# RG-LRU block: finer squares/factor pipeline between ScalarE and VectorE, regrouped activations, and an earlier slot for modulation section 9

A Trainium2 kernel in raw Bass, reviewed for correctness before it was run.

## The reference

~~~python
import jax, jax.numpy as jnp
from jax import lax
import numpy as np
D_MODEL = 1024
BATCH = 1
SEQ = 512
DEPTH = 2
GRID_W = 64
CTX_LEN = 256
N_MIXERS = 2
GLA_HEADS = 4
GLA_DK = D_MODEL // 2
GLA_DV = D_MODEL
GLA_HEAD_K = GLA_DK // GLA_HEADS
GLA_HEAD_V = GLA_DV // GLA_HEADS
GLA_GATE_RANK = 16
GLA_TAU = 16.0
GLA_CHUNK = 64
LRU_WIDTH = D_MODEL
LRU_BLOCKS = 4
LRU_BLOCK = LRU_WIDTH // LRU_BLOCKS
LRU_C = 8.0
CONV_W = 4
CONV_LEFT = 2
FFN_HIDDEN = -(-8 * D_MODEL // (3 * 256)) * 256
EPS = 1e-6
kernel_name = "hybrid_gla_rglru_prefix_dit"
def rmsnorm(x, g):
    xf = x.astype(jnp.float32)
    y = xf * lax.rsqrt(jnp.mean(xf * xf, axis=-1, keepdims=True) + EPS)
    return (y * g.astype(jnp.float32)).astype(x.dtype)
def swiglu(h, w1, w3, w2):
    return (jax.nn.silu(h @ w1) * (h @ w3)) @ w2
def _heads(t, n):
    B, L, F = t.shape
    return t.reshape(B, L, n, F // n).transpose(0, 2, 1, 3)
def _flip_if(t, rev, axis):
    return jnp.flip(t, axis=axis) if rev else t
def gla_chunked(q, k, v, log_a, s0):
    B, H, L, dk = q.shape
    dv = v.shape[-1]
    C = GLA_CHUNK
    N = L // C
    q = q.reshape(B, H, N, C, dk)
    k = k.reshape(B, H, N, C, dk)
    v = v.reshape(B, H, N, C, dv)
    b = jnp.cumsum(log_a.reshape(B, H, N, C, dk), axis=3)
    b_last = b[:, :, :, -1:, :]
    q_dec = q * jnp.exp(b)
    k_inv = k * jnp.exp(-b)
    k_to_end = k * jnp.exp(b_last - b)
    mask = jnp.tril(jnp.ones((C, C), dtype=bool))
    att = jnp.where(mask, jnp.einsum('bhnik,bhnjk->bhnij', q_dec, k_inv), 0.0)
    o_intra = jnp.einsum('bhnij,bhnjv->bhniv', att, v)
    u = jnp.einsum('bhnck,bhncv->bhnkv', k_to_end, v)
    decay = jnp.exp(b_last[:, :, :, 0, :])
    def step(s, inp):
        d, uu = inp
        return d[..., None] * s + uu, s
    s_final, s_prev = lax.scan(step, s0, (jnp.moveaxis(decay, 2, 0), jnp.moveaxis(u, 2, 0)))
    s_prev = jnp.moveaxis(s_prev, 0, 2)
    o_inter = jnp.einsum('bhnck,bhnkv->bhncv', q_dec, s_prev)
    return (o_intra + o_inter).reshape(B, H, L, dv), s_final
def gla_mixer(h_c, h_l, w_in, gw1, gw2, gb, hn_g, w_out, need_ctx):
    f32 = jnp.float32
    B = h_l.shape[0]
    def project(h):
        z = h @ w_in
        q, k, v, g = jnp.split(z, [GLA_DK, 2 * GLA_DK, 2 * GLA_DK + GLA_DV], axis=-1)
        q = _heads(q, GLA_HEADS).astype(f32) * (GLA_HEAD_K ** -0.5)
        return q, _heads(k, GLA_HEADS).astype(f32), _heads(v, GLA_HEADS).astype(f32), g
    def log_gate(h, d):
        z = (h @ gw1[d]) @ gw2[d] + gb[d]
        return _heads(jax.nn.log_sigmoid(z.astype(f32)) / GLA_TAU, GLA_HEADS)
    qc, kc, vc, gc = project(h_c)
    ql, kl, vl, gl = project(h_l)
    s0 = jnp.zeros((B, GLA_HEADS, GLA_HEAD_K, GLA_HEAD_V), f32)
    outs_c, outs_l = [], []
    for d in range(2):
        rev = d == 1
        oc, s_ctx = gla_chunked(_flip_if(qc, rev, 2), _flip_if(kc, rev, 2), _flip_if(vc, rev, 2),
                                _flip_if(log_gate(h_c, d), rev, 2), s0)
        ol, _ = gla_chunked(_flip_if(ql, rev, 2), _flip_if(kl, rev, 2), _flip_if(vl, rev, 2),
                            _flip_if(log_gate(h_l, d), rev, 2), s_ctx)
        outs_c.append(_flip_if(oc, rev, 2))
        outs_l.append(_flip_if(ol, rev, 2))
    def finish(o, g, h):
        Bh, H, L, dv = o.shape
        o = rmsnorm(o, hn_g).transpose(0, 2, 1, 3).reshape(Bh, L, H * dv)
        return ((o * jax.nn.silu(g.astype(f32))) @ w_out).astype(h.dtype)
    y_l = finish(outs_l[0] + outs_l[1], gl, h_l)
    y_c = finish(outs_c[0] + outs_c[1], gc, h_c) if need_ctx else None
    return y_c, y_l
def conv_centred(u, w, b):
    L = u.shape[1]
    up = jnp.pad(u, ((0, 0), (CONV_LEFT, CONV_W - 1 - CONV_LEFT), (0, 0)))
    y = b
    for j in range(CONV_W):
        y = y + up[:, j:j + L, :] * w[j]
    return y
def rglru_coeffs(u, wa, ba, wx, bx, lam):
    B, L, W = u.shape
    ub = u.reshape(B, L, LRU_BLOCKS, LRU_BLOCK)
    r = jax.nn.sigmoid(jnp.einsum('blgi,gij->blgj', ub, wa).reshape(B, L, W) + ba)
    i = jax.nn.sigmoid(jnp.einsum('blgi,gij->blgj', ub, wx).reshape(B, L, W) + bx)
    log_a = -LRU_C * r * jax.nn.softplus(-lam.astype(jnp.float32))
    a = jnp.exp(log_a)
    return a, jnp.sqrt(-jnp.expm1(2.0 * log_a)) * (i * u)
def linear_scan(a, b, h0):
    b = b.at[:, 0].add(a[:, 0] * h0)
    def comb(left, right):
        a1, b1 = left
        a2, b2 = right
        return a1 * a2, a2 * b1 + b2
    _, h = lax.associative_scan(comb, (a, b), axis=1)
    return h
def rglru_mixer(h_c, h_l, w_in, conv_w, conv_b, ga_w, ga_b, gx_w, gx_b, lam, w_out, need_ctx):
    f32 = jnp.float32
    B = h_l.shape[0]
    def branches(h):
        z = h @ w_in
        y, u = jnp.split(z, 2, axis=-1)
        return jax.nn.gelu(y.astype(f32)), conv_centred(u, conv_w, conv_b).astype(f32)
    yc, uc = branches(h_c)
    yl, ul = branches(h_l)
    h0 = jnp.zeros((B, LRU_WIDTH), f32)
    hs_c, hs_l = [], []
    for d in range(2):
        rev = d == 1
        a, b = rglru_coeffs(_flip_if(uc, rev, 1), ga_w[d], ga_b[d], gx_w[d], gx_b[d], lam[d])
        hc = linear_scan(a, b, h0)
        a, b = rglru_coeffs(_flip_if(ul, rev, 1), ga_w[d], ga_b[d], gx_w[d], gx_b[d], lam[d])
        hl = linear_scan(a, b, hc[:, -1])
        hs_c.append(_flip_if(hc, rev, 1))
        hs_l.append(_flip_if(hl, rev, 1))
    y_l = (((hs_l[0] + hs_l[1]) * yl) @ w_out).astype(h_l.dtype)
    y_c = (((hs_c[0] + hs_c[1]) * yc) @ w_out).astype(h_c.dtype) if need_ctx else None
    return y_c, y_l
def setup_inputs(seed: int = 0) -> dict:
    key = jax.random.key(seed)
    ks = list(jax.random.split(key, 32))
    n_gla = (DEPTH + 1) // 2
    n_lru = DEPTH // 2
    D = D_MODEL
    nrm = lambda k, shape, s: jax.random.normal(k, shape, jnp.float32) * s
    u_a = jax.random.uniform(ks[21], (n_lru, 2, LRU_WIDTH), jnp.float32, 0.9, 0.999)
    s_root = u_a ** (1.0 / LRU_C)
    return {
        'x': nrm(ks[0], (BATCH, SEQ, D), 1.0),
        'c': nrm(ks[1], (BATCH, D), 1.0),
        'ctx': nrm(ks[2], (BATCH, CTX_LEN, D), 1.0),
        'c_ctx': nrm(ks[3], (D,), 1.0),
        'norm_mix_g': 1.0 + nrm(ks[4], (DEPTH, D), 0.1),
        'norm_ffn_g': 1.0 + nrm(ks[5], (DEPTH, D), 0.1),
        'w_mod': nrm(ks[6], (DEPTH, D, 6 * D), D ** -0.5),
        'b_mod': nrm(ks[7], (DEPTH, 6 * D), 0.02),
        'gla_w_in': nrm(ks[8], (n_gla, D, 2 * GLA_DK + 2 * GLA_DV), D ** -0.5),
        'gla_gate_w1': nrm(ks[9], (n_gla, 2, D, GLA_GATE_RANK), D ** -0.5),
        'gla_gate_w2': nrm(ks[10], (n_gla, 2, GLA_GATE_RANK, GLA_DK), GLA_GATE_RANK ** -0.5),
        'gla_gate_b': nrm(ks[11], (n_gla, 2, GLA_DK), 0.5),
        'gla_head_norm_g': 1.0 + nrm(ks[12], (n_gla, GLA_HEAD_V), 0.1),
        'gla_w_out': nrm(ks[13], (n_gla, GLA_DV, D), GLA_DV ** -0.5),
        'lru_w_in': nrm(ks[14], (n_lru, D, 2 * LRU_WIDTH), D ** -0.5),
        'lru_conv_w': nrm(ks[15], (n_lru, CONV_W, LRU_WIDTH), CONV_W ** -0.5),
        'lru_conv_b': nrm(ks[16], (n_lru, LRU_WIDTH), 0.02),
        'lru_gate_a_w': nrm(ks[17], (n_lru, 2, LRU_BLOCKS, LRU_BLOCK, LRU_BLOCK), LRU_BLOCK ** -0.5),
        'lru_gate_a_b': nrm(ks[18], (n_lru, 2, LRU_WIDTH), 0.1),
        'lru_gate_x_w': nrm(ks[19], (n_lru, 2, LRU_BLOCKS, LRU_BLOCK, LRU_BLOCK), LRU_BLOCK ** -0.5),
        'lru_gate_x_b': nrm(ks[20], (n_lru, 2, LRU_WIDTH), 0.1),
        'lru_lambda': jnp.log(s_root) - jnp.log1p(-s_root),
        'lru_w_out': nrm(ks[22], (n_lru, LRU_WIDTH, D), LRU_WIDTH ** -0.5),
        'ffn_w1': nrm(ks[23], (DEPTH, D, FFN_HIDDEN), D ** -0.5),
        'ffn_w3': nrm(ks[24], (DEPTH, D, FFN_HIDDEN), D ** -0.5),
        'ffn_w2': nrm(ks[25], (DEPTH, FFN_HIDDEN, D), FFN_HIDDEN ** -0.5),
        'final_norm_g': 1.0 + nrm(ks[26], (D,), 0.1),
    }
def reference(x, c, ctx, c_ctx, norm_mix_g, norm_ffn_g, w_mod, b_mod,
              gla_w_in, gla_gate_w1, gla_gate_w2, gla_gate_b, gla_head_norm_g, gla_w_out,
              lru_w_in, lru_conv_w, lru_conv_b, lru_gate_a_w, lru_gate_a_b, lru_gate_x_w,
              lru_gate_x_b, lru_lambda, lru_w_out, ffn_w1, ffn_w3, ffn_w2, final_norm_g):
    B, S, D = x.shape
    rows = S // GRID_W
    def to_col(t):
        return t.reshape(B, rows, GRID_W, D).transpose(0, 2, 1, 3).reshape(B, S, D)
    def from_col(t):
        return t.reshape(B, GRID_W, rows, D).transpose(0, 2, 1, 3).reshape(B, S, D)
    h_ctx = ctx
    for i in range(DEPTH):
        last = i == DEPTH - 1
        j = i // N_MIXERS
        m_l = (jax.nn.silu(c) @ w_mod[i] + b_mod[i])[:, None, :]
        m_c = (jax.nn.silu(c_ctx) @ w_mod[i] + b_mod[i])[None, None, :]
        sh1, sc1, g1, sh2, sc2, g2 = jnp.split(m_l, 6, axis=-1)
        csh1, csc1, cg1, csh2, csc2, cg2 = jnp.split(m_c, 6, axis=-1)
        a_l = rmsnorm(x, norm_mix_g[i]) * (1.0 + sc1) + sh1
        a_c = rmsnorm(h_ctx, norm_mix_g[i]) * (1.0 + csc1) + csh1
        if i % N_MIXERS == 0:
            y_c, y_l = gla_mixer(a_c, a_l, gla_w_in[j], gla_gate_w1[j], gla_gate_w2[j], gla_gate_b[j],
                                 gla_head_norm_g[j], gla_w_out[j], not last)
        else:
            y_c, y_lc = rglru_mixer(a_c, to_col(a_l), lru_w_in[j], lru_conv_w[j], lru_conv_b[j],
                                    lru_gate_a_w[j], lru_gate_a_b[j], lru_gate_x_w[j], lru_gate_x_b[j],
                                    lru_lambda[j], lru_w_out[j], not last)
            y_l = from_col(y_lc)
        x = x + g1 * y_l
        f_l = rmsnorm(x, norm_ffn_g[i]) * (1.0 + sc2) + sh2
        x = x + g2 * swiglu(f_l, ffn_w1[i], ffn_w3[i], ffn_w2[i])
        if not last:
            h_ctx = h_ctx + cg1 * y_c
            f_c = rmsnorm(h_ctx, norm_ffn_g[i]) * (1.0 + csc2) + csh2
            h_ctx = h_ctx + cg2 * swiglu(f_c, ffn_w1[i], ffn_w3[i], ffn_w2[i])
    return rmsnorm(x, final_norm_g)
_drawn_inputs = setup_inputs
def setup_inputs(seed=0):
    import zlib
    import numpy as np
    out = dict(_drawn_inputs(seed))
    spreads = {}
    factors = {'lru_gate_a_b': 4.921}
    for name, (base, spread) in spreads.items():
        noise = np.random.default_rng([zlib.crc32(name.encode()), seed]).standard_normal(out[name].shape)
        drawn = base * np.exp(spread * noise) if base else spread * noise
        out[name] = __import__('jax').numpy.asarray(drawn.astype(out[name].dtype))
    for name, factor in factors.items():
        out[name] = (out[name] * factor).astype(out[name].dtype)
    return out
~~~

## The kernel before

This version passed the check below.

Parts that the change does not touch are left out, as marked.

~~~python
from contextlib import ExitStack, contextmanager
import concourse.bass as bass
from concourse import mybir
P = 128
F32 = mybir.dt.float32
F32R = mybir.dt.float32r
BF16 = mybir.dt.bfloat16
I32 = mybir.dt.int32
ALU = mybir.AluOpType
ACT = mybir.ActivationFunctionType
LAT, CTX = 512, 256
TOK = LAT + CTX
D = 1024
KT = D // P
HEADS = 4
CHUNK = 64
NCH = TOK // CHUNK
TT = TOK // P
TAU = 16.0
RANK = 16
EPS = 1e-6
GRID_W = 64
ROWS = LAT // GRID_W
FFN = 2816
FT = FFN // P
FFN_PARTS = [(0, 8), (8, 8), (16, 6)]
CONV_W = 4
LRU_C = 8.0
DK_SCALE = float(P) ** -0.5
BOTH = [(0, 0, LAT), (1, LAT, CTX)]
ONLY_LAT = [(0, 0, LAT)]
Q_TURN = 0
Q_STAT = [[4, 58], [0, 0]]
Q_T = 5
Q_HEAD = 6
PER_HEAD = 10
Q_NG = Q_HEAD + HEADS * PER_HEAD
# ... lines 38 to 40 left out
FFN_DUOS = sum(n + 4 for _, n in FFN_PARTS)
Q_STAT[1][0] = Q_FFN0 + FFN_DUOS
Q_LRU = Q_STAT[1][0] + 1
BLOCKS = 4
PER_BLOCK = 6
# ... lines 46 to 48 left out
Q_FINAL = Q_FFN1 + FFN_DUOS
C_GATE1 = 0
C_HEAD = 1
C_G = C_HEAD + 2 * HEADS
C_OUT0 = C_G + 4
C_FFN0 = C_OUT0 + 4
C_LRU = C_FFN0 + FFN_DUOS
C_OUT1 = C_LRU + 4 * BLOCKS
C_FFN1 = C_OUT1 + 4
CHUNKS = C_FFN1 + FFN_DUOS
assert (CHUNKS - 1) % 2 == 0 and (C_OUT1 + 1) % 2 == 0
SEC_FIRST = [1, 0]
SEC_HEAD = 2
V_BMOD, V_NMIX, V_NFFN = 0, 96, 112
V_C, V_GB, V_HN, V_CW, V_CB, V_BA, V_BX, V_LAM, V_END = 0, 16, 24, 26, 58, 66, 82, 98, 114
class Steps:
    def __init__(self, eng, sem):
        self.eng, self.sem, self.base, self.k, self.i, self.per = eng, sem, 0, 0, 0, 0
    def mark(self, ins):
        ins.then_inc(self.sem, 1)
        self.k += 1
    def wait(self):
        self.eng.wait_ge(self.sem, self.base + self.i * self.per + self.k)
    def link(self, ins):
        self.mark(ins)
        self.wait()
    @contextmanager
    def loop(self, n, per):
# ... lines 77 to 82 left out
def build(nc, x, c, ctx_in, c_ctx, norm_mix_g, norm_ffn_g, w_mod, b_mod, gla_w_in, gla_gate_w1, gla_gate_w2,
# ... lines 84 to 86 left out
    with es:
# ... lines 88 to 95 left out
        KB = 1024
        X_AT, A_AT, H_AT = region(24 * KB), region(48 * KB), region(48 * KB)
        W_AT, M_AT, T_AT = region(48 * KB), region(8 * KB), region(24 * KB)
        def small(name, shape, dt=F32):
# ... lines 100 to 102 left out
            return place(name, shape, dt, region(n))
        xres = place("xres", [P, KT, TOK], F32, X_AT)
        a_hi = place("a_hi", [P, KT, TOK], F32R, A_AT)
        a_lo = place("a_lo", [P, KT, TOK], F32R, A_AT + 24 * KB)
# ... lines 107 to 137 left out
        gate = place("gate", [P, 2, TOK], F32, T_AT)
        hid = place("hid", [P, 2, TOK], F32, T_AT + 6 * KB)
        GAP = 2
        UW = LAT + GAP + CTX
        lru_o = place("lru_o", [P, 8, LAT], F32, H_AT)
        lru_y = place("lru_y", [P, 2, LAT], F32, H_AT + 16 * KB)
        gates_r = place("gates_r", [P, 4, 2, TOK], F32, H_AT + 20 * KB)
        U_AT = H_AT + 44 * KB
        u_hi = place("u_hi", [P, 2, TOK], F32R, T_AT)
        u_lo = place("u_lo", [P, 2, TOK], F32R, T_AT + 6 * KB)
        scan_h = [place(f"scan_h{b}", [P, 2, TOK], F32, T_AT + 6 * KB * b) for b in range(2)]
        u_pad = place("u_pad", [P, 2, UW + 4], F32, T_AT + 12 * KB)
        UP_END = T_AT + 12 * KB + 2 * 4 * (UW + 4)
        u_conv = place("u_conv", [P, 2, UW], F32, -(-UP_END // 32) * 32)
        assert UP_END + 32 + 8 * UW <= T_AT + 24 * KB + 1024
        a_squares = xres[:, 0:6, LAT:TOK]
        final_g = place("final_g", [P, D], F32, M_AT)
        y_rows = [place(f"y_rows{b}", [P, D], F32, T_AT + 4 * KB * b) for b in range(4)]
        y_junk = place("y_junk", [P, D], F32, T_AT + 16 * KB)
        region(512)
        ident = small("ident", [P, P])
        ones = small("ones", [P, P])
        mask = small("mask", [P, 2, P])
        resets = small("resets", [P, NCH, CHUNK], BF16)
        vec = small("vec", [P, 2, P])
        cs = small("cs", [P, KT, 2])
        mod = small("mod", [P, 2 * 6, KT, 2])
        gain = small("gain", [P, 4, KT, 2])
        decay = small("decay", [P, 2, NCH])
        lru_c = small("lru_c", [P, 2, 16])
        lw = small("lw", [P, 4, 16])
# ... lines 169 to 171 left out
        duo_psum = [es.enter_context(nc.psum_tensor(f"duo{b}", [P, 3, 512], F32)) for b in range(2)]
        vec_psum = es.enter_context(nc.psum_tensor("vec_psum", [P, 512], F32))
        mod_psum = es.enter_context(nc.psum_tensor("mod_psum", [P, 512], F32))
        def sem(name):
            return es.enter_context(nc.semaphore(name))
# ... lines 177 to 195 left out
        early_hi, early_split = sem("early_hi"), sem("early_split")
        conv_done, u_ready, sig_done, tanh_done, a_sq, factor, root, scanned, lruc_ready = (
            sem("conv_done"), sem("u_ready"), sem("sig_done"), sem("tanh_done"), sem("a_sq"), sem("factor"),
            sem("root"), sem("scanned"), sem("lruc_ready"))
        u_rounded = sem("u_rounded")
# ... lines 201 to 228 left out
        A_READY = {key: KT * n - (6 if n > 4 else 0) for key, n in A_ORDER.items()}
        block = es.enter_context(nc.Block())
        @block.sync
        def _(sp):
# ... lines 233 to 244 left out
            def mod_pieces(u, layer, col, pieces=range(8)):
                v = w_mod[layer].rearrange("(k p) n -> p k n", p=P)
                for p in pieces:
                    sp.wait_ge(mod_used, whole(u) + p + 1)
                    sp.dma_start(mod_ring[p % 2][:], v[:, :, bass.ds(col + p * P, P)]).then_inc(mod_loaded[p % 2], 16)
            def mod_section(s, pieces=range(8)):
                mod_pieces(8 * (s - SEC_HEAD), s // 6, (s % 6) * D, pieces)
            def rows(dst, src):
# ... lines 253 to 266 left out
            def first_section(b):
                sec = SEC_FIRST[b]
                for k in range(0, KT, 2):
                    sp.dma_start(mod_first[b][:, k:k + 2], w_mod[0].rearrange("(k p) n -> p k n", p=P)[
                        :, k:k + 2, sec * D:(sec + 1) * D]).then_inc(first_loaded[b][k // 2], 16)
            first_section(0)
            sp.dma_start(x_rows[:, 0:4], x[0].rearrange("(t p) n -> p t n", p=P)).then_inc(x_loaded, 16)
# ... lines 274 to 298 left out
            gate_columns(1)
            mod_section(5)
            mod_section(6, (0, 1))
            gate_columns(2)
            mod_section(6, (2, 3))
            gate_columns(3)
            mod_section(6, (4, 5))
            columns(C_OUT0, gla_w_out[0], 0)
            mod_section(6, (6, 7))
            for n in range(1, 4):
                columns(C_OUT0 + n, gla_w_out[0], 256 * n)
            def ffn_loads(layer, section):
                ch = C_FFN0 if layer == 0 else C_FFN1
                for part, (first, n) in enumerate(FFN_PARTS):
                    begin = 0
                    if part == 0:
                        columns(ch, ffn_w1[layer], first * P)
                        columns(ch + 1, ffn_w3[layer], first * P)
                        mod_section(section)
                        begin = 1
                    with sp.Fori(begin, n // 2) as i:
# ... lines 320 to 327 left out
            ffn_loads(0, 7)
            ga = lru_gate_a_w[0].rearrange("d g (k p) j -> d g p k j", p=P)
            gx = lru_gate_x_w[0].rearrange("d g (k p) j -> d g p k j", p=P)
            columns(C_LRU, lru_w_in[0], D)
            for n in range(BLOCKS):
                ch = C_LRU + 1 + 4 * n
                columns(ch, lru_w_in[0], 256 * n)
                if n == 0:
                    mod_section(8)
                if n < BLOCKS - 1:
                    ch += 1
                    columns(ch, lru_w_in[0], D + 256 * (n + 1))
                for d in range(2):
                    r = raw[par(ch + 1 + d)]
                    load(ch + 1 + d, (r[:, 0:2], ga[d, n]), (r[:, 2:4], gx[d, n]))
            columns(C_OUT1, lru_w_out[0], 0)
            columns(C_OUT1 + 1, lru_w_out[0], 256)
            mod_section(9)
            mod_section(10)
            for n in range(2, 4):
                columns(C_OUT1 + n, lru_w_out[0], 256 * n)
            ffn_loads(1, 11)
            sp.wait_ge(mod_used, 2 + 8 * 10)
            sp.dma_start(final_g[:], final_norm_g.partition_broadcast(P)).then_inc(final_g_loaded, 16)
            y_dram = out[0].rearrange("(t p) n -> t p n", p=P)
            for t in range(4):
                wait_moved(sp, Q_FINAL + t)
                sp.dma_start(y_dram[t], y_rows[t][:]).then_inc(stored, 16)
            sp.wait_ge(stored, 64)
        @block.gpsimd
        def _(pool):
            pool.memset(raw[0][:, :, 0:P], 0.0).then_inc(pads_made, 1)
            pool.memset(ident[:], 0.0)
# ... lines 361 to 386 left out
            for m in range(6):
                if m % 2 == 0:
                    pool.wait_ge(scanned, m // 2 + 2)
                pool.tensor_copy(a_hi[:, m, 0:LAT], lru_o[:, m]).then_inc(early_hi, 1)
                pool.wait_ge(early_hi, m + 1)
                pool.tensor_tensor(a_lo[:, m, 0:LAT], lru_o[:, m], a_hi[:, m, 0:LAT].bitcast(F32),
                                   ALU.subtract).then_inc(early_split, 1)
            with pool.Fori(0, (CHUNKS - C_OUT1 - 2) // 2) as i:
# ... lines 395 to 397 left out
        def _(pe):
# ... lines 399 to 433 left out
            def split_wait(layer):
                def wait(k):
                    if layer == 0:
                        pe.wait_ge(a_ready, A_READY[("out", 0)] + k + 1)
                    elif k < 6:
                        pe.wait_ge(early_split, k + 1)
                    else:
                        pe.wait_ge(a_ready, A_READY[("out", 1)] + k - 5)
                return wait
            def mod_piece(s, p):
                u = plus(p, 8 * (s - SEC_HEAD)) if not isinstance(s, tuple) else (8 * (s[0] - SEC_HEAD) + p, 8, s[2])
# ... lines 445 to 453 left out
                mm.then_inc(mod_used, 1)
            def turn(s, h):
                reg = isinstance(h, tuple)
                pe.wait_ge(mod_rowed, 2 * whole(s) + (h[2] if reg else h) + 1)
# ... lines 458 to 506 left out
            with pe.Fori(0, HEADS) as h:
# ... lines 508 to 549 left out
                mod_piece(sec, 3)
                pe.wait_ge(mod_ready, whole(sec))
                wait_moved(pe, qt)
                wait_moved(pe, qv)
                for g, (d, chunks) in enumerate(STATE_GROUPS):
# ... lines 555 to 562 left out
                    if g == 1:
                        wait_moved(pe, plus(q0, 5))
                        turn(sec, 0)
                    if g >= 1:
                        mod_piece(sec, 3 + g)
                mod_piece(sec, 7)
                for g in range(4):
                    wait_moved(pe, plus(q0, 5 + g)) if g >= 2 else None
# ... lines 571 to 585 left out
                                    mm = pe.matmul(duo(par(qo))[:, tau // 2, c0 + CHUNK * (n % 2):c0 + CHUNK * (n % 2) + CHUNK],
                                                   states[:, s, v * P:(v + 1) * P],
                                                   q_dec[:, d, n * CHUNK:(n + 1) * CHUNK], start=False,
                                                   stop=n % 2 == 1 and d == 1, skip_group_check=True)
                mm.then_inc(duo_done, 1)
                turn(sec, 1)
            with pe.Fori(0, 2) as i:
                for b in range(2):
                    rms_sum((Q_NG + 2 * b, 4, i), BOTH, o_sum[b], o_summed, 2 * i + b + 1)
                    tile_pair((C_G + b, 2, i), (Q_NG + 2 * b + 1, 4, i), BOTH, a_hi, a_lo,
                              pieces=lambda p: mod_piece(6, (2 * b + p, 4, i))).then_inc(duo_done, 1)
                turn(6, (0, 1, i))
            def project_out(layer, parts):
                c0, q0 = (C_OUT0, Q_OUT0) if layer == 0 else (C_OUT1, Q_OUT1)
                if layer == 1:
                    for sec in (9, 10):
                        for h in range(2):
                            mod_pair(sec, h)
                            turn(sec, h)
                with pe.Fori(0, 2) as i:
                    for b in range(2):
                        tile_pair((c0 + b, 2, i), (q0 + b, 2, i), parts, a_hi, a_lo,
                                  ready=split_wait(layer) if b == 0 else None).then_inc(duo_done, 1)
            def ffn(layer, parts):
                ch, q = (C_FFN0, Q_FFN0) if layer == 0 else (C_FFN1, Q_FFN1)
                mod_pair(7 if layer == 0 else 11, 0)
                rms_sum(Q_STAT[layer][1], parts, sqsum, summed, SUMMED[2 * layer + 1])
                turn(7 if layer == 0 else 11, 0)
                mod_pair(7 if layer == 0 else 11, 1)
                turn(7 if layer == 0 else 11, 1)
                hb = 0 if layer == 0 else FT // 2
                for part, (first, n) in enumerate(FFN_PARTS):
                    with pe.Fori(0, n // 2) as i:
                        tile_pair((ch, 2, i), (q, 2, i), parts, a_hi, a_lo,
# ... lines 620 to 627 left out
                    ch, q = ch + 4, q + 4
            def mod_pair(s, half_):
                for p in range(4 * half_, 4 * half_ + 4):
                    mod_piece(s, p)
            project_out(0, BOTH)
            ffn(0, BOTH)
            mod_pair(8, 0)
            rms_sum(Q_STAT[1][0], BOTH, sqsum, summed, SUMMED[2])
            turn(8, 0)
            mod_pair(8, 1)
            turn(8, 1)
            tile_pair(C_LRU, Q_LRU, BOTH, a_hi, a_lo, ready=a_wait(("prep", 1, 0))).then_inc(duo_done, 1)
            def lru_block(n, ch, q, last):
                tile_pair(ch, q, ONLY_LAT, a_hi, a_lo).then_inc(duo_done, 1)
                if not last:
                    ch, q = plus(ch, 1), plus(q, 1)
                    tile_pair(ch, q, BOTH, a_hi, a_lo).then_inc(duo_done, 1)
                pe.wait_ge(u_ready, n + 1)
                for gi in range(4):
                    tile_pair(plus(ch, 1 + gi // 2), plus(q, 1 + gi), BOTH, u_hi, u_lo, rows=2, k0=2 * (gi % 2)
                              ).then_inc(duo_done, 1)
            with pe.Fori(0, BLOCKS - 1) as n:
                lru_block(n, (C_LRU + 1, 4, n), (Q_LRU + 1, PER_BLOCK, n), False)
            lru_block(BLOCKS - 1, C_OUT1 - 3, Q_OUT1 - 5, True)
            project_out(1, ONLY_LAT)
            ffn(1, ONLY_LAT)
            wait_moved(pe, Q_FINAL - 2)
            wait_moved(pe, Q_FINAL - 1)
            for t in range(4):
                q = Q_FINAL + t
                duo_wait(q)
                for f in range(KT):
                    mm = pe.transpose(duo(q)[:, f // 4, (f % 4) * P:(f % 4 + 1) * P], xres[:, f, t * P:(t + 1) * P],
                                      ident[:])
                mm.then_inc(duo_done, 1)
        @block.scalar
        def _(act):
            steps = Steps(act, act_step)
            def high(ch, q_before, cols=256, rows=8):
                if not isinstance(ch, tuple) and ch >= CHUNKS:
                    return
# ... lines 669 to 676 left out
            def tile_psum(q, t, part):
                ps = duo(par(q))
                return ps[:, t, :] if part == 0 else ps[:, 2, t * CTX:(t + 1) * CTX]
            def square(pair, n, width):
                if not isinstance(pair, tuple) and pair >= 2 or isinstance(pair, tuple) and pair[0] >= 2:
                    act.wait_ge(summed, whole(pair) - 1)
                act.activation(sq[par(pair)][:, :, 0:width], xres[:, bass.ds(2 * whole(n), 2), 0:width], ACT.Square
                               ).then_inc(squared, 1)
            def prep(layer, which, parts):
# ... lines 686 to 688 left out
                for part, s, w in parts:
                    ins = act.activation(rinv[:, s:s + w], tile_psum(q, 0, part), ACT.Sqrt, bias=eps[:, 0:1],
                                         scale=1.0 / D)
                    if part == parts[-1][0]:
                        moved(ins, q)
                sec = 6 * layer + 3 * which
                if n == 0:
                    first_copy(1)
                    act.wait_ge(mod_ready, 2)
                for m in range(KT):
# ... lines 699 to 706 left out
                    if n > 0 and m == 0:
                        row_copy([0, 7, 8, 11][n], 1)
            def row_copy(s, h):
                h = h[2] if isinstance(h, tuple) else h
                act.wait_ge(mod_used, 8 * whole(s) + 4 * h - 10)
# ... lines 712 to 783 left out
            def head_square(h):
                if h:
                    act.wait_ge(o_summed, h)
                act.activation(o_sq[:], o_all[:, 2 * h:2 * h + 2], ACT.Square).then_inc(o_squared, 1)
            def output_gate(h):
                q = Q_NG + 2 * h + 1
# ... lines 790 to 811 left out
            def split_out(layer, parts):
# ... lines 813 to 823 left out
                residual_loop(c0, q0, PAIRS[2 * layer + 1], width)
            def residual_loop(c0, q0, pair, width, last=False):
                with act.Fori(0, 2) as i:
                    for b in range(2):
                        if not last:
                            high((c0 + 2 + b, 2, i), (q0 + b, 2, i))
                        wait_moved(act, (q0 + b, 2, i))
                        if pair is not None:
                            square((pair + b, 2, i), (b, 2, i), width)
            def ffn(layer, parts):
                ch, q = (C_FFN0, Q_FFN0) if layer == 0 else (C_FFN1, Q_FFN1)
                for part, (first, n) in enumerate(FFN_PARTS):
                    with act.Fori(0, n // 2) as i:
                        wait_done(act, (q, 2, i))
                        act.wait_ge(duo_moved[(q + 1) % 2], half((q + 1, 2, i)))
                        for k, s, w in parts:
                            ins = act.activation(gate[:, :, s:s + w], part_psum(q, k), ACT.Silu)
                            if k == parts[-1][0]:
                                moved(ins, q)
                        high((ch + 2, 2, i), (q, 2, i))
                        high((ch + 3, 2, i), (q + 1, 2, i))
                    ch, q = ch + n, q + n
                    last = layer == 1 and part == len(FFN_PARTS) - 1
                    if last:
                        for b in range(2):
                            high(ch + 2 + b, q + b)
                    elif part == len(FFN_PARTS) - 1:
                        residual_loop(ch, q, PAIRS[2], TOK)
                    else:
                        with act.Fori(0, 2) as i:
                            for b in range(2):
                                high((ch + 2 + b, 2, i), (q + b, 2, i))
                    ch, q = ch + 4, q + 4
            split_out(0, BOTH)
            row_copy(7, 0)
            prep(0, 1, BOTH)
            ffn(0, BOTH)
            row_copy(8, 0)
            prep(1, 0, BOTH)
            def block_input(q):
                wait_done(act, q)
                steps.mark(act.activation(u_pad[:, :, 2:2 + LAT], part_psum(q, 0), ACT.Copy))
                moved(act.activation(u_pad[:, :, 2 + LAT + GAP:2 + UW], part_psum(q, 1), ACT.Copy), q)
            def lru_block(n, ch, q, last):
                cg = plus(ch, 1 if last else 2)
                qg = plus(q, 1 if last else 2)
                if not last:
                    high(cg, q, rows=4)
                act.wait_ge(conv_done, n + 1)
                act.wait_ge(scanned, n + 1)
                steps.mark(act.activation(u_hi[:, :, 0:LAT], u_conv[:, :, 0:LAT], ACT.Copy))
                act.activation(u_hi[:, :, LAT:TOK], u_conv[:, :, LAT + GAP:UW], ACT.Copy).then_inc(u_rounded, 1)
                wait_done(act, q)
                moved(act.activation(lru_y[:], part_psum(q, 0), ACT.Gelu_apprx_tanh), q)
                if last:
                    high(cg + 1, q, rows=4)
                else:
                    high(plus(cg, 1), plus(q, 1), rows=4)
                    block_input(plus(q, 1))
                for d in range(2):
                    for g in range(2):
                        qd = plus(qg, 2 * d + g)
                        col = (V_BX if g else V_BA) + 8 * d
                        wait_done(act, qd)
                        for t in range(2):
                            for part, s, w in BOTH:
                                ins = act.activation(gates_r[:, 2 * d + g, t, s:s + w], tile_psum(qd, t, part),
                                                     ACT.Sigmoid, bias=vec[:, 1, bass.ds(col + 2 * n + t, 1)])
                                if t == 1 and part == 1:
                                    moved(ins, qd)
                                else:
                                    steps.mark(ins)
                    wait_moved(act, plus(qg, 2 * d))
                    if d == 0:
                        wait_done(act, plus(qg, 3))
                    for t in range(2):
                        steps.mark(act.activation(scan_h[d][:, t], gates_r[:, 2 * d, t], ACT.Tanh,
                                                  scale=lru_c[:, 0, bass.ds(8 * d + 2 * n + t, 1)]))
                    high(plus(cg, 2 + d), plus(qg, 1 + 2 * d))
                steps.wait()
                for d in range(2):
                    for t in range(2):
                        steps.mark(act.activation(gates_r[:, 2 * d, t], gates_r[:, 2 * d, t], ACT.Exp,
                                                  scale=lru_c[:, 1, bass.ds(8 * d + 2 * n + t, 1)]))
                steps.wait()
                if last:
                    row_copy(9, 0)
                for d in range(2):
                    act.wait_ge(factor, 3 * n + 1 + d)
                    act.activation(a_squares, gates_r[:, 2 * d].rearrange("p t (j n) -> p (t j) n", n=CTX), ACT.Square
                                   ).then_inc(a_sq, 1)
                for d in range(2):
                    act.wait_ge(factor, 3 * n + 2 + d)
                    act.activation(scan_h[d][:], scan_h[d][:], ACT.Sqrt).then_inc(root, 1)
            act.wait_ge(lruc_ready, 1)
            block_input(Q_LRU)
            high(C_LRU + 2, Q_LRU)
            with steps.loop(BLOCKS - 1, 22) as n:
                lru_block(n, (C_LRU + 1, 4, n), (Q_LRU + 1, PER_BLOCK, n), False)
            lru_block(BLOCKS - 1, C_OUT1 - 3, Q_OUT1 - 5, True)
            row_copy(9, 1)
            for half_ in range(2):
                row_copy(10, half_)
            split_out(1, ONLY_LAT)
            row_copy(11, 0)
            prep(1, 1, ONLY_LAT)
            ffn(1, ONLY_LAT)
            for t in range(4):
                q = Q_FINAL + t
                wait_done(act, q)
                steps.link(act.activation(y_junk[:], duo(q)[:, 0:2, :].rearrange("p b n -> p (b n)"), ACT.Square,
                                          accum_out=ysum[:, 0, t:t + 1]))
                act.activation(ysum[:, 1, t:t + 1], ysum[:, 0, t:t + 1], ACT.Sqrt, bias=eps[:, 0:1], scale=1.0 / D
                               ).then_inc(y_rooted, 1)
        @block.vector
        def _(dve):
# ... lines 940 to 943 left out
            def tile_psum(q, t, part):
                ps = duo(par(q))
                return ps[:, t, :] if part == 0 else ps[:, 2, t * CTX:(t + 1) * CTX]
            def section(s, row):
                dve.wait_ge(mod_turned, 2 * whole(s) + 2 if s != 9 else 22)
                r = whole(row)
                ps, c0 = (mod_psum, 0) if s in (0, 1) else (vec_psum, turn_column(s))
                dve.tensor_tensor(mod[:, bass.ds(r, 1)].rearrange("p o m v -> p (o m) v"),
                                  ps[:, c0:c0 + 16].rearrange("p (m v) -> p m v", v=2),
                                  vec[:, 0, bass.ds(V_BMOD + 8 * r, 8)].unsqueeze(2).broadcast_to([P, 8, 2]),
                                  ALU.add).then_inc(mod_ready, 1)
            def add_squares(pair, n, width):
                dve.wait_ge(squared, whole(pair) + 1)
                for t in range(2):
                    ins = dve.tensor_tensor(sqsum[:, 0:width], sqsum[:, 0:width], sq[par(pair)][:, t, 0:width], ALU.add)
                    if t == 0:
                        steps.link(ins)
                ins.then_inc(summed, 1)
                dve.wait_ge(summed, whole(pair) + 1)
            def clear_sum():
                steps.link(dve.memset(sqsum[:], 0.0))
            def prep(layer, which, parts):
                n = 2 * layer + which
                width = parts[-1][1] + parts[-1][2]
                g = vec[:, 0, (V_NMIX if which == 0 else V_NFFN) + 8 * layer:][:, 0:8]
                sec = 6 * layer + 3 * which
                dve.wait_ge(mod_ready, [1, 6, 8, 11][n])
                steps.link(dve.scalar_tensor_tensor(out=gain[:, n], in0=mod[:, sec + 1], scalar=1.0,
                                                    in1=g.unsqueeze(2).broadcast_to([P, 8, 2]), op0=ALU.add,
                                                    op1=ALU.mult))
                wait_moved(dve, Q_STAT[layer][which])
# ... lines 975 to 1005 left out
            dve.wait_ge(vec_ready, 1)
            steps.wait()
            lam = vec[:, 1, V_LAM:V_LAM + 16]
            steps.link(dve.tensor_scalar(lw[:, 1], lam, -1.0, 0.0, ALU.mult, ALU.max))
            steps.link(dve.tensor_scalar(lw[:, 2], lam, 0.0, None, ALU.max))
            dve.tensor_tensor(lw[:, 3], lw[:, 1], lw[:, 2], ALU.add).then_inc(l_w, 1)
            section(0, SEC_FIRST[0])
            dve.memset(gate2[:], 0.0).then_inc(gate2_zeroed, 1)
# ... lines 1014 to 1096 left out
            def head_sum(h):
                dve.wait_ge(o_squared, h + 1)
                dve.tensor_tensor(o_sum[h % 2][:], o_sq[:, 0], o_sq[:, 1], ALU.add).then_inc(o_summed, 1)
            def split_low(layer, m, width):
                src = o_all if layer == 0 else lru_o
# ... lines 1102 to 1110 left out
            for h in range(HEADS):
# ... lines 1112 to 1116 left out
                for t in range(2):
                    o = o_all[:, 2 * h + t]
                    steps.mark(dve.scalar_tensor_tensor(out=o, in0=o, scalar=vec[:, 1, V_HN + t:V_HN + t + 1],
                                                        in1=o_rinv[:, h], op0=ALU.mult, op1=ALU.mult))
                steps.wait()
                if h < HEADS - 1:
                    apply_gate(h)
# ... lines 1124 to 1159 left out
            def ffn(layer, parts):
                q = Q_FFN0 if layer == 0 else Q_FFN1
                width = parts[-1][1] + parts[-1][2]
                for part, (first, n) in enumerate(FFN_PARTS):
                    with steps.loop(n // 2, 2 if len(parts) == 2 else 1) as i:
# ... lines 1165 to 1174 left out
                        steps.link(dve.tensor_copy(hh, hid[:, :, 0:width]))
                        dve.tensor_tensor(h_lo[:, bass.ds(2 * i, 2), 0:width], hid[:, :, 0:width], hh.bitcast(F32),
                                          ALU.subtract).then_inc(hid_ready, 1)
                        dve.wait_ge(hid_ready, HID[layer][part] + i + 1)
# ... lines 1179 to 1192 left out
            def conv(n, q):
                wait_moved(dve, q)
                for j in range(CONV_W):
                    for t in range(2):
                        col = vec[:, 1, bass.ds(V_CW + 8 * j + 2 * n + t, 1)]
                        if j == 0:
                            ins = dve.tensor_scalar(u_conv[:, t], u_pad[:, t, 0:UW], col,
                                                    vec[:, 1, bass.ds(V_CB + 2 * n + t, 1)], ALU.mult, ALU.add)
                        else:
                            ins = dve.scalar_tensor_tensor(out=u_conv[:, t], in0=u_pad[:, t, j:j + UW], scalar=col,
                                                           in1=u_conv[:, t], op0=ALU.mult, op1=ALU.add)
                        if j == CONV_W - 1 and t == 1:
                            ins.then_inc(conv_done, 1)
                        else:
                            steps.mark(ins)
                    if j < CONV_W - 1:
                        steps.wait()
            def lru_block(n, q, last):
                qg = plus(q, 1 if last else 2)
                dve.wait_ge(u_rounded, n + 1)
                steps.mark(dve.tensor_tensor(u_lo[:, :, 0:LAT], u_conv[:, :, 0:LAT], u_hi[:, :, 0:LAT].bitcast(F32),
                                             ALU.subtract))
                dve.tensor_tensor(u_lo[:, :, LAT:TOK], u_conv[:, :, LAT + GAP:UW], u_hi[:, :, LAT:TOK].bitcast(F32),
                                  ALU.subtract).then_inc(u_ready, 1)
                for d in range(2):
                    wait_moved(dve, plus(qg, 1 + 2 * d))
                    g = gates_r[:, 2 * d + 1]
                    steps.mark(dve.tensor_tensor(g[:, :, 0:LAT], g[:, :, 0:LAT], u_conv[:, :, 0:LAT], ALU.mult))
                    ins = dve.tensor_tensor(g[:, :, LAT:TOK], g[:, :, LAT:TOK], u_conv[:, :, LAT + GAP:UW], ALU.mult)
                    if d == 0:
                        steps.mark(ins)
                ins.then_inc(factor, 1)
                if not last:
                    dve.wait_ge(factor, 3 * n + 1)
                    conv(n + 1, plus(q, 1))
                for d in range(2):
                    dve.wait_ge(a_sq, 2 * n + d + 1)
                    h = scan_h[d][:].rearrange("p t (j n) -> p (t j) n", n=CTX)
                    dve.scalar_tensor_tensor(out=h, in0=a_squares, scalar=1.0, in1=h, op0=ALU.add,
                                             op1=ALU.mult).then_inc(factor, 1)
                dve.wait_ge(factor, 3 * n + 3)
                for d in range(2):
                    dve.wait_ge(root, 2 * n + d + 1)
                    g = gates_r[:, 2 * d + 1]
                    steps.link(dve.tensor_tensor(g, g, scan_h[d][:], ALU.mult))
                    order_ = slice(None, None, -1) if d else slice(None)
                    for t in range(2):
                        a_, b_, o_ = gates_r[:, 2 * d, t], gates_r[:, 2 * d + 1, t], scan_h[d][:, t]
                        cx = [v[:, LAT:TOK][:, order_] for v in (o_, a_, b_)]
                        steps.mark(dve.tensor_tensor_scan(*cx, 0.0, ALU.mult, ALU.add))
                    steps.wait()
                    for t in range(2):
                        a_, b_, o_ = gates_r[:, 2 * d, t], gates_r[:, 2 * d + 1, t], scan_h[d][:, t]
                        lt = [v[:, 0:LAT][:, order_] for v in (o_, a_, b_)]
                        last_ = o_[:, LAT:LAT + 1] if d else o_[:, TOK - 1:TOK]
                        steps.mark(dve.tensor_tensor_scan(*lt, last_, ALU.mult, ALU.add))
                    steps.wait()
                steps.link(dve.tensor_tensor(scan_h[0][:, :, 0:LAT], scan_h[0][:, :, 0:LAT], scan_h[1][:, :, 0:LAT],
                                             ALU.add))
                wait_moved(dve, q)
                dve.tensor_tensor(lru_o[:, bass.ds(2 * n, 2)], scan_h[0][:, :, 0:LAT], lru_y[:], ALU.mult
                                  ).then_inc(scanned, 1)
            conv(0, Q_LRU)
            with steps.loop(BLOCKS - 1, 22) as n:
                lru_block(n, (Q_LRU + 1, PER_BLOCK, n), False)
            lru_block(BLOCKS - 1, Q_OUT1 - 5, True)
            project_out(1, ONLY_LAT)
            prep(1, 1, ONLY_LAT)
            section(11, 11)
            ffn(1, ONLY_LAT)
            dve.wait_ge(final_g_loaded, 16)
            for t in range(4):
                q = Q_FINAL + t
                dve.wait_ge(y_rooted, t + 1)
                steps.link(dve.reciprocal(ysum[:, 2, t:t + 1], ysum[:, 1, t:t + 1]))
                moved(dve.scalar_tensor_tensor(out=y_rows[t][:], in0=duo(q)[:, 0:2, :].rearrange("p b n -> p (b n)"),
                                               scalar=ysum[:, 2, t:t + 1], in1=final_g[:], op0=ALU.mult,
                                               op1=ALU.mult), q)
SCAN = [[8, 9, 10, 11, 0, 1, 2, 3, 4, 5, 6, 7], [11, 10, 9, 8, 7, 6, 5, 4, 3, 2, 1, 0]]
STATE_BASE = [11, 0]
STATE_AFTER = [{n: STATE_BASE[d] + s for s, n in enumerate(SCAN[d][:11])} for d in range(2)]
STATE_BEFORE = [{n: (STATE_BASE[d] + s - 1 if s else None) for s, n in enumerate(SCAN[d])} for d in range(2)]
STATE_GROUPS = [(1, SCAN[1][0:6]), (1, SCAN[1][6:11]), (0, SCAN[0][0:6]), (0, SCAN[0][6:11])]
HID = [[0, 4, 8], [11, 15, 19]]
HI_SPLIT = [0, 16, 24, 34]
PAIRS = [0, 4, 8, 12]
SUMMED = [4, 8, 12, 16]
A_ORDER = {("prep", 0, 0): 0, ("out", 0): 1, ("prep", 0, 1): 2, ("prep", 1, 0): 3, ("out", 1): 4, ("prep", 1, 1): 5}
_INS = ["x", "c", "ctx", "c_ctx", "norm_mix_g", "norm_ffn_g", "w_mod", "b_mod", "gla_w_in", "gla_gate_w1",
# ... lines 1282 to 1284 left out
def kernel(**inputs):
# ... lines 1286 to 1291 left out
    for name in _INS:
        a = _np.ascontiguousarray(inputs[name])
        arrays[f"in_{name}_dram"] = a
        args.append(nc.dram_tensor(f"in_{name}_dram", a.shape, _mybir.dt.from_np(a.dtype), kind="ExternalInput").ap())
    args.append(nc.dram_tensor("out_dram", (1, LAT, D), _mybir.dt.float32, kind="ExternalOutput").ap())
# ... lines 1297 to 1300 left out
~~~

## The change

The change shortens the RG-LRU phase. The scratch for a² is cut into two halves so that ScalarE squares and VectorE multiplies alternate per half, and the sigmoids of both directions now run together, ahead of all the tanh calls. Modulation section 9 moves into the last block, where TensorE otherwise waits for the convolved input. The rounding of the second following weight chunk goes to the end of the block, and the direction sum is written into `scan_h[1]`.

~~~diff
--- before.py
+++ after.py
@@ -149,9 +149,9 @@
         u_pad = place("u_pad", [P, 2, UW + 4], F32, T_AT + 12 * KB)
         UP_END = T_AT + 12 * KB + 2 * 4 * (UW + 4)
         u_conv = place("u_conv", [P, 2, UW], F32, -(-UP_END // 32) * 32)
         assert UP_END + 32 + 8 * UW <= T_AT + 24 * KB + 1024
-        a_squares = xres[:, 0:6, LAT:TOK]
+        a_squares = [xres[:, 3 * t:3 * t + 3, LAT:TOK] for t in range(2)]
         final_g = place("final_g", [P, D], F32, M_AT)
         y_rows = [place(f"y_rows{b}", [P, D], F32, T_AT + 4 * KB * b) for b in range(4)]
         y_junk = place("y_junk", [P, D], F32, T_AT + 16 * KB)
         region(512)
@@ -339,11 +339,11 @@
                     columns(ch, lru_w_in[0], D + 256 * (n + 1))
                 for d in range(2):
                     r = raw[par(ch + 1 + d)]
                     load(ch + 1 + d, (r[:, 0:2], ga[d, n]), (r[:, 2:4], gx[d, n]))
+            mod_section(9)
             columns(C_OUT1, lru_w_out[0], 0)
             columns(C_OUT1 + 1, lru_w_out[0], 256)
-            mod_section(9)
             mod_section(10)
             for n in range(2, 4):
                 columns(C_OUT1 + n, lru_w_out[0], 256 * n)
             ffn_loads(1, 11)
@@ -597,12 +597,11 @@
                 turn(6, (0, 1, i))
             def project_out(layer, parts):
                 c0, q0 = (C_OUT0, Q_OUT0) if layer == 0 else (C_OUT1, Q_OUT1)
                 if layer == 1:
-                    for sec in (9, 10):
-                        for h in range(2):
-                            mod_pair(sec, h)
-                            turn(sec, h)
+                    for h in range(2):
+                        mod_pair(10, h)
+                        turn(10, h)
                 with pe.Fori(0, 2) as i:
                     for b in range(2):
                         tile_pair((c0 + b, 2, i), (q0 + b, 2, i), parts, a_hi, a_lo,
                                   ready=split_wait(layer) if b == 0 else None).then_inc(duo_done, 1)
@@ -641,8 +640,12 @@
                 tile_pair(ch, q, ONLY_LAT, a_hi, a_lo).then_inc(duo_done, 1)
                 if not last:
                     ch, q = plus(ch, 1), plus(q, 1)
                     tile_pair(ch, q, BOTH, a_hi, a_lo).then_inc(duo_done, 1)
+                else:
+                    for h in range(2):
+                        mod_pair(9, h)
+                        turn(9, h)
                 pe.wait_ge(u_ready, n + 1)
                 for gi in range(4):
                     tile_pair(plus(ch, 1 + gi // 2), plus(q, 1 + gi), BOTH, u_hi, u_lo, rows=2, k0=2 * (gi % 2)
                               ).then_inc(duo_done, 1)
@@ -868,8 +871,11 @@
                 cg = plus(ch, 1 if last else 2)
                 qg = plus(q, 1 if last else 2)
                 if not last:
                     high(cg, q, rows=4)
+                else:
+                    row_copy(9, 0)
+                    row_copy(9, 1)
                 act.wait_ge(conv_done, n + 1)
                 act.wait_ge(scanned, n + 1)
                 steps.mark(act.activation(u_hi[:, :, 0:LAT], u_conv[:, :, 0:LAT], ACT.Copy))
                 act.activation(u_hi[:, :, LAT:TOK], u_conv[:, :, LAT + GAP:UW], ACT.Copy).then_inc(u_rounded, 1)
@@ -892,37 +898,37 @@
                                 if t == 1 and part == 1:
                                     moved(ins, qd)
                                 else:
                                     steps.mark(ins)
-                    wait_moved(act, plus(qg, 2 * d))
                     if d == 0:
-                        wait_done(act, plus(qg, 3))
+                        high(plus(cg, 2), plus(qg, 1))
+                steps.wait()
+                wait_moved(act, plus(qg, 2))
+                wait_moved(act, plus(qg, 3))
+                for d in range(2):
                     for t in range(2):
                         steps.mark(act.activation(scan_h[d][:, t], gates_r[:, 2 * d, t], ACT.Tanh,
                                                   scale=lru_c[:, 0, bass.ds(8 * d + 2 * n + t, 1)]))
-                    high(plus(cg, 2 + d), plus(qg, 1 + 2 * d))
                 steps.wait()
                 for d in range(2):
                     for t in range(2):
                         steps.mark(act.activation(gates_r[:, 2 * d, t], gates_r[:, 2 * d, t], ACT.Exp,
                                                   scale=lru_c[:, 1, bass.ds(8 * d + 2 * n + t, 1)]))
                 steps.wait()
-                if last:
-                    row_copy(9, 0)
+                for k in range(4):
+                    act.wait_ge(factor, 5 * n + (1 if k < 2 else k))
+                    act.activation(a_squares[k % 2], gates_r[:, 2 * (k // 2), k % 2].rearrange("p (j n) -> p j n", n=CTX),
+                                   ACT.Square).then_inc(a_sq, 1)
                 for d in range(2):
-                    act.wait_ge(factor, 3 * n + 1 + d)
-                    act.activation(a_squares, gates_r[:, 2 * d].rearrange("p t (j n) -> p (t j) n", n=CTX), ACT.Square
-                                   ).then_inc(a_sq, 1)
-                for d in range(2):
-                    act.wait_ge(factor, 3 * n + 2 + d)
+                    act.wait_ge(factor, 5 * n + 3 + 2 * d)
                     act.activation(scan_h[d][:], scan_h[d][:], ACT.Sqrt).then_inc(root, 1)
+                high(plus(cg, 3), plus(qg, 3))
             act.wait_ge(lruc_ready, 1)
             block_input(Q_LRU)
             high(C_LRU + 2, Q_LRU)
             with steps.loop(BLOCKS - 1, 22) as n:
                 lru_block(n, (C_LRU + 1, 4, n), (Q_LRU + 1, PER_BLOCK, n), False)
             lru_block(BLOCKS - 1, C_OUT1 - 3, Q_OUT1 - 5, True)
-            row_copy(9, 1)
             for half_ in range(2):
                 row_copy(10, half_)
             split_out(1, ONLY_LAT)
             row_copy(11, 0)
@@ -1222,16 +1228,16 @@
                     if d == 0:
                         steps.mark(ins)
                 ins.then_inc(factor, 1)
                 if not last:
-                    dve.wait_ge(factor, 3 * n + 1)
+                    dve.wait_ge(factor, 5 * n + 1)
                     conv(n + 1, plus(q, 1))
-                for d in range(2):
-                    dve.wait_ge(a_sq, 2 * n + d + 1)
-                    h = scan_h[d][:].rearrange("p t (j n) -> p (t j) n", n=CTX)
-                    dve.scalar_tensor_tensor(out=h, in0=a_squares, scalar=1.0, in1=h, op0=ALU.add,
+                for k in range(4):
+                    dve.wait_ge(a_sq, 4 * n + k + 1)
+                    h = scan_h[k // 2][:, k % 2].rearrange("p (j n) -> p j n", n=CTX)
+                    dve.scalar_tensor_tensor(out=h, in0=a_squares[k % 2], scalar=1.0, in1=h, op0=ALU.add,
                                              op1=ALU.mult).then_inc(factor, 1)
-                dve.wait_ge(factor, 3 * n + 3)
+                dve.wait_ge(factor, 5 * n + 5)
                 for d in range(2):
                     dve.wait_ge(root, 2 * n + d + 1)
                     g = gates_r[:, 2 * d + 1]
                     steps.link(dve.tensor_tensor(g, g, scan_h[d][:], ALU.mult))
@@ -1246,12 +1252,12 @@
                         lt = [v[:, 0:LAT][:, order_] for v in (o_, a_, b_)]
                         last_ = o_[:, LAT:LAT + 1] if d else o_[:, TOK - 1:TOK]
                         steps.mark(dve.tensor_tensor_scan(*lt, last_, ALU.mult, ALU.add))
                     steps.wait()
-                steps.link(dve.tensor_tensor(scan_h[0][:, :, 0:LAT], scan_h[0][:, :, 0:LAT], scan_h[1][:, :, 0:LAT],
+                steps.link(dve.tensor_tensor(scan_h[1][:, :, 0:LAT], scan_h[0][:, :, 0:LAT], scan_h[1][:, :, 0:LAT],
                                              ALU.add))
                 wait_moved(dve, q)
-                dve.tensor_tensor(lru_o[:, bass.ds(2 * n, 2)], scan_h[0][:, :, 0:LAT], lru_y[:], ALU.mult
+                dve.tensor_tensor(lru_o[:, bass.ds(2 * n, 2)], scan_h[1][:, :, 0:LAT], lru_y[:], ALU.mult
                                   ).then_inc(scanned, 1)
             conv(0, Q_LRU)
             with steps.loop(BLOCKS - 1, 22) as n:
                 lru_block(n, (Q_LRU + 1, PER_BLOCK, n), False)
~~~

## The check

The check is the build for the chip, then a run in the instruction-level simulator with its race detector on. The run must end, and the outputs must be finite and agree with the reference within bounds. The ways it can end:

A. it passes
B. a data race: two accesses to the same memory (SBUF, PSUM or DRAM) that nothing orders, a PSUM bank conflict among them
C. a semaphore race: a wait that different increments can meet, or an increment or clear that is not ordered with a wait and can change what the wait sees
D. deadlock or hang: instructions wait on each other for ever, whether the build finds the cycle, the simulator stops, or the run times out
E. NaN or inf turns up in an output or on the way
F. wrong values: finite, but they differ from the reference by more than the check allows
G. a read of memory that was never written or still holds another tile's data, or an access out of bounds
H. the build refuses the kernel: no space, an operand or instruction that the hardware rules do not allow, or a check of the builder such as low-precision accumulation
I. the chip stops the program with an error

## The review, before the run

**Factor and square handshake (most rewritten).** `factor` now gets 1 + 4 = 5 increments per block, all from VectorE.
- ScalarE waits for `5 * n + (1 if k < 2 else k)`, which is 5n+1, 5n+1, 5n+2, 5n+3.
- Square k=2 overwrites `a_squares[0]` only after multiply k=0 has read it. Square k=3 does the same for `a_squares[1]` after k=1.
- In the next block the first two squares need 5(n+1)+1, which lies past every read of the old block.
- The roots wait for 5n+3 (k=0,1: `scan_h[0]` complete) and 5n+5 (`scan_h[1]` complete).
- VectorE waits for `a_sq` at 4n+k+1 against four increments per block.
- No cycle appears: multiply k needs square k, and square k+2 needs multiply k.

**Shapes.** `xres[:, 3 * t:3 * t + 3, LAT:TOK]` is [P,3,256]. A 768-wide row rearranged with n=256 has the same shape. The two halves are disjoint and together cover the old scratch.

**Tanh over aliased memory.** `scan_h[0]` lies on `u_hi` and `scan_h[1]` on `u_lo`, so TensorE must have finished all four gate tiles. The explicit `wait_done(act, plus(qg, 3))` is gone. The sigmoid loop, however, calls `wait_done(act, qd)` for qg+3 before any tanh is issued.

Sigmoid results reach tanh through `steps.wait()` and `wait_moved(act, plus(qg, 2))`. The latter counts the parity of qg as well, so it covers the unmarked last writes of gates 0 and 2. VectorE sees the finished tanh because ScalarE waits on its steps before the exponentials and squares.

**Step counts.** ScalarE per looped block: 1 + 1 + 12 + 4 + 4 = 22. VectorE: 1 + 3 + 7 + 10 + 1 = 22. Both match `steps.loop(BLOCKS - 1, 22)`.

**Direction sum.** Writing `scan_h[1]` in place is elementwise at equal addresses. The next `u_hi` still waits for `scanned`, and `u_lo` waits behind `u_rounded`.

**Weight chunks.** The order of `high` stays cg, cg+1, cg+2, cg+3. Chunk cg+2 waits for qg+1 and cg+3 for qg+3, the last readers of the same parity. Deferring cg+3 is harmless: its first user is the next block's second tile (or the last block's gates, or output chunk 1), after this block. The pool's early writes into `a_hi` come after its split of chunk `C_OUT1 + 1`, hence still after TensorE's last gate tile.

**Section 9, the place that deserves least trust.** Three engines are reordered and parts of the helpers are not shown.
- The sync engine issues section 9 after chunks C_OUT1-3 to C_OUT1-1. The last of these needs only chunk C_OUT1-3 split, which ScalarE rounds inside block 2.
- Pieces 0 and 1 need `mod_used` of 57 and 58. The value is already 2 + 56 = 58. Each later piece needs only the piece two before it.
- TensorE does the y tile, then four pieces, reaching 62. `row_copy(9, 0)` waits for 72 − 10 = 62. `turn(9, 0)` waits for `mod_rowed` 19. Four more pieces reach 66, which frees `row_copy(9, 1)`.
- Only then does ScalarE round `u_hi`, which leads to `u_ready` 4. TensorE reaches that wait after `turn(9, 1)`, so there is no cycle.
- Chunk `C_OUT1` is loaded afterwards, and ScalarE first asks for it after the d=0 sigmoids.

**PSUM.** TensorE sits at `turn` while ScalarE reads `mod_psum`. VectorE still reads section 9 only at `mod_turned` 22, after section 10 is turned. Section 8's read likely already precedes the block loop.

**Row buffer.** Its address is not shown. The old copy ran in the same block with gates, scans and `lru_o` live, so the same free areas serve now. If it lies on `u_pad`, conv(3) precedes the factor increments that ScalarE waited for in block 2.

**Numerics.** The formula, the operand order and the fp32 dtypes are unchanged.

Chances: A 89%, B 4%, C 1%, D 3%, E 0.5%, F 1%, G 0.5%, H 0.9%, I 0.1%.

Forecast: A

## The result

The version passed the check.

## An earlier try

An earlier version of this change failed with a data race:

~~~text
PsumBankConflict: PSUM bank conflict (core 0): Activation READ(mod_psum) and the earlier PE WRITE(mod_psum) both use PSUM bank 7, partitions 0-31, and nothing orders them: the earlier instruction is PE instruction #7096 and engine Activation is only synchronized with PE instructions through #7064. Two engines may not access one 2048-byte PSUM bank within the same 32-partition quadrant at the same time, reads included and whether or not their bytes overlap (here partitions 0-1 on PE and 0-1 on Activation): the bank is one single-ported RAM per partition and the hardware does not arbitrate. On trn2 the NEFF runs to completion and NRT reports TRAINIUM_NC_ERROR_TYPE_PSUM_COLLISION (NRT_EXEC_COMPLETED_WITH_ERR, code 1004), a colliding read can return corrupted data and a colliding Activation or DVE write is mostly dropped; measured for every pairing of a PE write, an Activation read or write and a DVE read or write in one block, clean across quadrants and across banks. Order the two with a semaphore wait, or put them on different banks. (neuron-cc's scheduler fences such pairs, in a pass concourse does not run; Tile serializes the accesses to each PSUM bank.)
[cut]
~~~

From that version to this one:

~~~diff
--- before.py
+++ after.py
@@ -922,19 +922,18 @@
                     act.wait_ge(factor, 5 * n + 3 + 2 * d)
                     act.activation(scan_h[d][:], scan_h[d][:], ACT.Sqrt).then_inc(root, 1)
                 high(plus(cg, 3), plus(qg, 3))
             act.wait_ge(lruc_ready, 1)
             block_input(Q_LRU)
             high(C_LRU + 2, Q_LRU)
             with steps.loop(BLOCKS - 1, 22) as n:
                 lru_block(n, (C_LRU + 1, 4, n), (Q_LRU + 1, PER_BLOCK, n), False)
             lru_block(BLOCKS - 1, C_OUT1 - 3, Q_OUT1 - 5, True)
-            row_copy(9, 1)
             for half_ in range(2):
                 row_copy(10, half_)
             split_out(1, ONLY_LAT)
             row_copy(11, 0)
             prep(1, 1, ONLY_LAT)
             ffn(1, ONLY_LAT)
             for t in range(4):
                 q = Q_FINAL + t
                 wait_done(act, q)
~~~

## Which parts matter

Each of these was run through the same check:

- the change without its part at lines 896 to 902 (from `wait_moved(act, plus(qg, 2 * d))`) of the kernel before: failed with a data race ("RaceCondition: Single-core race (core 0) / READ(raw1_55) without proper synchronization with prior op WRITE(raw1_55) that updates raw_loaded1 to 944, but this READ only waited on raw_loaded1 >= 928. The prior op is SDMA packets on HWDGE queue of SP (qSPDynamicHW) engines 0,1,2,3,4,5,6,7,8,9,10,11,12,13,14,15 (#204 on engine 0). / Prior Instruction I-590 :  SP DMACopy wait:S[lo_ready]>=58 out=[dt.float32@raw1_55_set:[[2048, 128], [256, 2], [1, 256]]] in=[dt.float32@in_lru_gate_a_w_dram_set+327680:[[256, 128], [32768, 2], [1, 256]]] queue=qSPDynamicHW mode")

## Why

The change moves two kinds of single-use work, modulation row copies and weight-chunk roundings. It also recounts the handshake on the a² scratch. The shown failures concern the first two.

**Row copies of section 9.** ScalarE reads `mod_psum` in `row_copy`, gated by `act.wait_ge(mod_used, 8 * whole(s) + 4 * h - 10)`. For section 9 that is 62 and 66.
- TensorE reaches 58 + 4 = 62 after `mod_pair(9, 0)`. It then stands at `turn(9, 0)` until `mod_rowed` is 19.
- The second half repeats this with 66 and 20, so each half is read while TensorE waits.
- This holds only if each half is copied once. The earlier try kept `row_copy(9, 1)` after the last block as well as inside it. Its wait for 66 was met long before, so nothing kept the second copy off TensorE's section 10 writes.
- The check reported `Activation READ(mod_psum)` against `PE WRITE(mod_psum)` in bank 7. A stray copy reading directly fits best. Deleting that line was the only difference, and the check then passed.

**Place of the section 9 load.** ScalarE now waits for section 9 early in the last block, before `high(cg + 1, q, rows=4)`, which rounds chunk `C_OUT1 - 1`.
- On the sync engine, `columns(C_OUT1 + 1, ...)` reuses that chunk's raw buffer.
- Had `mod_section(9)` stayed behind that load, the sync engine would wait for a rounding that ScalarE issues only after its row copies. Those would wait for TensorE, and TensorE for section 9's data, which comes later in the sync engine's order. That would be a deadlock (not run).
- Now the last load before section 9 is chunk `C_OUT1 - 1`. It needs only chunk `C_OUT1 - 3`, rounded in block 2.

**One rounding per chunk.** The new code calls `high(plus(cg, 2), plus(qg, 1))` after the d = 0 sigmoids and `high(plus(cg, 3), plus(qg, 3))` at the end.
- The left-out run restored the old `high(plus(cg, 2 + d), ...)` in the loop while the one at the end stayed, so cg+3 was rounded twice.
- With `C_LRU` = 51, block 0 has cg+3 = 57. The next load into `raw1` is chunk 59, gate weights for block 1, d = 1. That is `lru_gate_a_w` offset 5 × 65536 = 327680, the offset in the message.
- The load waited for `lo_ready` 58, enough once chunks 0 to 57 are split. The second rounding waited only for `raw_loaded1 >= 928`, while the load raises it to 944.
- So the two halves of that move belong together. This run says nothing about the waits ahead of tanh.

**The a² scratch.** `factor` rises by 5 per block and `a_sq` by 4.
- Squares wait for 5n+1, 5n+1, 5n+2 and 5n+3. Squares 2 and 3 therefore reuse a half only after multiplies 0 and 1 have read it.
- Waiting for 5n+1 in all four would let square 2 overwrite `a_squares[0]` too early (not run).
- Roots wait for 5n+3 and 5n+5, after each direction's two multiplies.

**Tanh over the convolved input.** `scan_h[0]` and `scan_h[1]` share addresses with `u_hi` and `u_lo`. The sigmoid loop's `wait_done(act, qd)` reaches qg+3 before any tanh. `steps.wait()` and the two `wait_moved` calls cover the sigmoid writes.

No run isolates the factor counts, the new target of the direction sum, or the deferred rounding by itself. The pass shows only that they hold together.

## On a chip

The pass covers ordering and values as the simulator models them; no chip run and no timing is shown, so whether the finer handshake gains speed is open. The Trainium skill's page "ScalarE: Activation LUTs" gives the shipped sqrt table a loose budget (65536 ULP) and exp 400; agreement with the reference on the chip would need its own measurement.

## The review in hindsight

The forecast was right. The step that decided it was the section 9 trace with real numbers: 58, 62, `mod_rowed` 19 and 66 placed in code order on three engines, plus which chunk load stands before `mod_section(9)`. The factor counts also agree with the code.

One real thinness: the sentence "TensorE sits at `turn` while ScalarE reads `mod_psum`" depends on exactly one `row_copy` per half. The review did not say that the diff's deletion of `row_copy(9, 1)` after the last block supplies this, and the earlier try, which differed only in keeping that line, failed. Likewise "Deferring cg+3 is harmless" checks the later user and the order, but not that the old call in the loop had to vanish in the same edit. The left-out run raced there. Both deletions are visible in the diff.

## What to carry to other kernels

When work guarded by a "counter at least N" wait is moved, check that the old call is gone. A later duplicate finds its wait already met and can run beside the next user of the buffer; both failing runs came from such a duplicate, one in PSUM and one in a load buffer. Count each copy, rounding or load as exactly one per item, across the loop and the code after it. The Trainium skill's page "PSUM — Partial Sum Buffer" says two engines on one bank and quadrant at the same time collide even on different bytes, so a stray read is enough.
